# Two-layer network: three token-mixing branches, then a routed 32-expert feed-forward layer

A Trainium2 kernel in Tile, and a series of changes to it. Each change is traced through the code, then its result is given.

Each layer mixes tokens in three branches, adds a residual, normalizes, routes 256 tokens to two of 32 experts each, and sums the expert outputs into four PSUM tiles `po`. The experts after the first four are ranked by token count; each owns one to three blocks of 32 slots, and one-hot matrices gather blocks of eight into `xg` and scatter the results back through `st`. Per expert, `hidden` fills `g2`, `turn_g` transposes it into `gT`, and `project` writes `yh` and `yl`; tokens beyond the blocks go through `spilled`. Expert weight tiles come by DMA into 21 slots of four rings, handed out by `room` in a fixed order. Tile derives all semaphores from tile accesses and slots, and runtime `If` blocks skip empty blocks.

## The inputs

The reference program's inputs, by name, type and shape:

~~~text
x: float32 [1, 256, 1024]
positions: int32 [1, 256]
w_in: float32 [2, 1024, 7680]
conv_w: float32 [2, 31, 512]
conv_b: float32 [2, 512]
conv_ln_g: float32 [2, 512]
conv_ln_b: float32 [2, 512]
da_lambda: float32 [2, 4, 64]
da_norm_g: float32 [2, 128]
hg_lb: float32 [2, 512]
hg_norm_g: float32 [2, 128]
w_branch: float32 [2, 3, 512, 1024]
b_gate: float32 [2, 3, 1024]
w_out: float32 [2, 1024, 1024]
ln1_g: float32 [2, 1024]
ln1_b: float32 [2, 1024]
router_group: float32 [2, 1024, 4]
router_group_b: float32 [2, 4]
router_expert: float32 [2, 4, 1024, 8]
router_expert_b: float32 [2, 4, 8]
exp_w1: float32 [2, 32, 1024, 512]
exp_w3: float32 [2, 32, 1024, 512]
exp_w2: float32 [2, 32, 512, 1024]
ln2_g: float32 [2, 1024]
ln2_b: float32 [2, 1024]
~~~

## The kernel

This version passes the check below. Parts that the changes do not touch are left out, as marked.

~~~python
import math
from contextlib import ExitStack, nullcontext
import numpy as np
import concourse.bass as bass
import concourse.tile as tile
from concourse import mybir
from concourse._compat import with_exitstack
F32 = mybir.dt.float32
F32R = mybir.dt.float32r
BF16 = mybir.dt.bfloat16
I32 = mybir.dt.int32
U32 = mybir.dt.uint32
AF = mybir.ActivationFunctionType
OP = mybir.AluOpType
AX = mybir.AxisListType
ENG = mybir.EngineType
PSUM = bass.MemoryType.PSUM
DEPTH = 2
NE = 32
STATIC = 4
GROUPS = [(8, 9), (10, 11), (12, 13), (0, 15), (14, 16, 17), (1, 18), (2, 19), (3, 20), (4, 27), (5, 26), (6, 25),
          (7, 21, 22), (23, 24)]
ORDER = [r for g in GROUPS for r in g]
def width(e):
    if e < STATIC:
        return 2
    r = ORDER[e - STATIC]
    return 3 if r < 7 else 2 if r < 15 else 1
FIRST = np.cumsum([0] + [width(e) for e in range(NE)]).tolist()
NB = 4 * (len(GROUPS) + STATIC // 2)
NS = NB - 2 * STATIC
OWNER = [e for e in range(NE) for _ in range(width(e))]
ALPHA = (2 * DEPTH) ** 0.25
EPS = 1e-5
KC = 31
RING_A = 5
RING_B = 8
RING_C = 5
RING_D = 3
RING_ORDER = "BBBBBBBBCCCCCAAAAADDD"
CONV_LOW = 1500
SPLIT_HIGH = 500
OUT_HIGH = 40
X1_HIGH = 200
W2_LOW = 0
SORT_LOW = 0
BEHIND = 7
RT_HIGH = 100
HG_LOW = -300
CV_LOW = 300
AT_LOW = 300
SHARE = (1, 2, 3)
SHARES = [1] * 15
CM = [0, 1, 5, 6, 9, 10, 11, 12, 13, 14]
TM = [2, 3, 4, 7, 8]
INV_FREQ = [1.0, 0.1939227432012558, 0.03760603070259094, 0.007292664609849453,
            0.0014142135623842478, 0.00027424818836152554, 5.3182957344688475e-05,
            1.0313385246263351e-05]
C_W, C_B, C_LG, C_LB, C_N = 0, 124, 128, 132, 136
G_B, G_LN, G_N = 0, 24, 56
F_UP = 363 + 32 + 2 * 52
R_LAM, R_DAG, R_HGG, R_RB = 0, 256, 384, 512
R_N = 548
def spill(e):
    return e < STATIC or 512 // (ORDER[e - STATIC] + 1) > 32 * width(e)
# ... lines 66 to 75 left out
def _lay(inputs):
    g = {k: np.asarray(v) for k, v in inputs.items()}
    L = DEPTH
# ... lines 79 to 90 left out
    def chan(v, n):
        return v.reshape(L, n, 128).transpose(0, 2, 1)
# ... lines 93 to 126 left out
NAMES = ("x", "xT", "pos", "w_cm", "w_tm", "w_br", "w_out", "w1", "w3", "w2", "conv", "chan", "hg_lb", "lnp",
         "rows", "wr", "c_sum", "c_lev", "c_f")
def bc(ap, shape):
    return ap.to_broadcast(shape)
def rowbc(ap_row, n):
    return bass.AP(tensor=ap_row.tensor, offset=ap_row.offset, ap=[[0, 128], [1, n]])
@with_exitstack
def kernel_body(ctx: ExitStack, tc: tile.TileContext, *aps, layers=DEPTH, experts=NE, dbg=None):
    nc = tc.nc
    A = dict(zip(NAMES, aps))
    out = aps[len(NAMES)]
    V, S, T, G = nc.vector, nc.scalar, nc.tensor, nc.gpsimd
    def probe(name, ap):
        if dbg is not None and name in dbg:
            nc.gpsimd.dma_start(dbg[name], ap)
    cp = ctx.enter_context(tc.tile_pool(name="const", bufs=1))
    ring_a = ctx.enter_context(tc.tile_pool(name="ring_a", bufs=RING_A))
    sm = ctx.enter_context(tc.tile_pool(name="small", bufs=2))
    lc = ctx.enter_context(tc.tile_pool(name="lc", bufs=1))
    behind = [None]
    def wload(src, first=None):
        src = src.rearrange("p a b -> p (a b)")
        ps = []
        for i in range(2):
            w = first
            if i > 0 or first is None:
                w = ring_a.tile([128, 2048], F32, name="wa")
                behind[0] = nc.sync.dma_start(w, src[:, 2048 * i:2048 * i + 2048])
            ps.append(w)
        return ps
    x = cp.tile([128, 2, 1024], F32, name="x")
    cf = cp.tile([128, F_UP], F32, name="cf")
# ... lines 159 to 166 left out
    spread = cp.tile([128, 128], F32, name="spread")
    which = cp.tile([128, 4], F32, name="which")
    cub = cp.tile([128, 2, 128], BF16, name="cub")
    upperb, onesb = cub[:, 0, :], cub[:, 1, :]
    cos = cp.tile([128, 2, 8], F32, name="cos")
    sin = cp.tile([128, 2, 8], F32, name="sin")
    lbA = cp.tile([128, 4], F32, name="lbA")
    lbC = cp.tile([128, 4], F32, name="lbC")
    lbM = cp.tile([128, 4], F32, name="lbM")
    posi = cp.tile([128, 2], I32, name="posi")
    hlb = cp.tile([128, DEPTH, 4], F32, name="hlb")
    def rsqrt(dst, v, n, pool):
        ve = pool.tile([128, n], F32, name=f"rv{n}", bufs=2)
        V.tensor_scalar(ve, v, EPS, None, op0=OP.add)
        ti = pool.tile([128, n], I32, name=f"ri{n}", bufs=2)
        V.tensor_scalar(ti, ve.bitcast(I32), 1, None, op0=OP.logical_shift_right)
        y = pool.tile([128, n], F32, name=f"ry{n}", bufs=2)
        V.tensor_scalar(y.bitcast(I32), ti, -1, 0x5F3759DF, op0=OP.mult, op1=OP.add)
        for it in range(2):
            w = pool.tile([128, n], F32, name=f"rw{n}", bufs=2)
            u = pool.tile([128, n], F32, name=f"ru{n}", bufs=2)
# ... lines 188 to 197 left out
            y2 = pool.tile([128, n], F32, name=f"ry{n}", bufs=2)
# ... lines 199 to 205 left out
    def tables(rp):
        MAGIC = 12582912.0
        sh = [128, 2, 8]
        posf = rp.tile([128, 2], F32, name="posf")
        V.tensor_copy(posf, posi)
        ang = rp.tile(sh, F32, name="ang")
        V.tensor_tensor(ang, bc(posf.unsqueeze(2), sh), bc(cf[:, None, 192:200], sh), op=OP.mult)
        n = rp.tile(sh, F32, name="n")
# ... lines 214 to 216 left out
        nh = rp.tile(sh, F32, name="nh")
# ... lines 218 to 221 left out
        nl = rp.tile(sh, F32, name="nl")
# ... lines 223 to 230 left out
        for p in parts:
            for nn in (nh, nl):
                r2 = rp.tile(sh, F32, name="r2", bufs=2)
# ... lines 234 to 236 left out
        rc = rp.tile(sh, F32, name="rc")
        V.tensor_scalar(rc, r, -lim, lim, op0=OP.max, op1=OP.min)
        S.activation(sin, rc, AF.Sin)
        hs = rp.tile(sh, F32, name="hs")
# ... lines 241 to 245 left out
        mx = rp.tile([128, 4], F32, name="mx")
        V.tensor_max(mx, hlb[:, 0, :], hlb[:, 1, :])
        e0 = rp.tile([128, 2, 4], F32, name="e0")
        V.tensor_sub(e0, hlb, bc(mx[:, None, :], [128, 2, 4]))
        S.activation(e0, e0, AF.Exp)
        sm_ = rp.tile([128, 4], F32, name="sm_")
# ... lines 252 to 254 left out
        lbv = rp.tile([128, 4], F32, name="lbv")
# ... lines 256 to 258 left out
        for src, dst in ((lbv, lbA), (lbM, lbC)):
            z = rp.tile([128, 4], F32, name="z", bufs=2)
            V.tensor_scalar(z, src, 0.0, -1.0e30, op0=OP.is_le, op1=OP.mult)
            c = rp.tile([128, 4], F32, name="c", bufs=2)
# ... lines 263 to 265 left out
    def ln_stats(st, tb, half):
        V.bn_stats(st[:, tb, half, :], x[:, tb, 512 * half:512 * half + 512])
    def ln_scales(st, tb):
        mv = sm.tile([128, 2], F32, name=f"lnmv{tb}")
        V.bn_aggr(mv, st[:, tb])
        rs = sm.tile([128, 1], F32, name=f"lnrs{tb}")
        rsqrt(rs, mv[:, 1:2], 1, sm)
        return mv[:, 0:1], rs
    def normalize(tb, mean, rs, eng):
        if eng is S:
            nm = sm.tile([128, 1], F32, name="nm")
            V.scalar_tensor_tensor(nm, mean, -1.0, rs, op0=OP.mult, op1=OP.mult)
        for h in range(2):
            xv = x[:, tb, 512 * h:512 * h + 512]
            if eng is S:
                S.activation(xv, xv, AF.Identity, bias=nm, scale=rs)
            else:
                V.tensor_scalar(xv, xv, mean, rs, op0=OP.subtract, op1=OP.mult)
    def affine(dst, g, b, eng, scale=1.0):
        for tb in range(2):
            for c in (slice(0, 512), slice(512, 1024)):
                eng.tensor_mul(dst[:, tb, c], x[:, tb, c], g[:, 0, c])
                eng.tensor_add(dst[:, tb, c], dst[:, tb, c], b[:, 0, c])
                if scale != 1.0:
                    eng.tensor_scalar(dst[:, tb, c], dst[:, tb, c], scale, None, op0=OP.mult)
    def split(hi, lo, src):
        S.copy(hi, src)
        V.tensor_sub(lo, src, hi)
    for l in range(layers):
        lin = 0.8 - 0.6 * math.exp(-0.3 * l)
        if l > 0:
            lnc = lc.tile([128, 32], F32, name="lnc")
            nc.sync.dma_start(lnc, A["chan"][l - 1][:, G_LN:G_LN + 32])
        ch = lc.tile([128, G_N], F32, name="ch")
        lam = lc.tile([128, 1], F32, name="lam")
        wsum = lc.tile([128, 72], F32, name="wsum")
        left = ExitStack()
        right = ExitStack()
        sp = left.enter_context(tc.tile_pool(name="sp", bufs=4, reuse_waits="tile"))
        xp = left.enter_context(tc.tile_pool(name="xp", bufs=1, reuse_waits="tile"))
        pmm = left.enter_context(tc.tile_pool(name="pmm", bufs=2, space=PSUM, reuse_waits="tile"))
        p1 = left.enter_context(tc.tile_pool(name="p1", bufs=3, space=PSUM, reuse_waits="tile"))
        wk = right.enter_context(tc.tile_pool(name="wk", bufs=1, side="right", reuse_waits="tile"))
        def T4(shape, dt=F32):
            return wk.tile(shape, dt, name="t4", bufs=3)
        def P1(shape):
            return p1.tile(shape, F32, name="p1")
        def PC(shape):
            return p1.tile(shape, F32, name="pc", bufs=1)
        xh = xp.tile([128, 8, 256], F32R, name="xh")
        xl = xp.tile([128, 8, 256], F32R, name="xl")
        wr = xp.tile([128, 8, 36], F32, name="wr")
        row = wk.tile([128, R_N], F32, name="row")
        first = None
        if l == 0:
            src = A["w_cm"][0, CM.index(1)].rearrange("p a b -> p (a b)")
            first = ring_a.tile([128, 2048], F32, name="wa")
# ... lines 323 to 348 left out
        def wsplit(wv, dst=None, high=SPLIT_HIGH):
            if dst is None:
                hi = sp.tile([128, 512], F32R, name="whi")
                lo = sp.tile([128, 512], F32R, name="wlo")
# ... lines 353 to 358 left out
            return hi, lo
        def mm3(ps, a, b, first, last):
            (ah, al), (bh, bl) = a, b
            T.matmul(ps, ah, bh, start=first, stop=False)
            T.matmul(ps, ah, bl, start=False, stop=False)
            T.matmul(ps, al, bh, start=False, stop=last)
        def chunk_cm(c):
# ... lines 366 to 368 left out
            ps = pmm.tile([128, 4, 256], F32, name="mm")
# ... lines 370 to 380 left out
        def mm_tm(ps, wp, k, tb, ah, al):
            tt = slice(128 * tb, 128 * tb + 128)
            mm3(ps, (ah[:, k, tt], al[:, k, tt]), wp, k == 0, k == 7)
        def chunk_tm(src, ah, al, high=SPLIT_HIGH, c=None):
# ... lines 385 to 387 left out
            ps = pmm.tile([128, 2, 512], F32, name="mm")
# ... lines 389 to 397 left out
            def matmul(*a, **k):
                with tc.high_priority(offset=-low[0]):
                    T.matmul(*a, **k)
            @staticmethod
            def transpose(*a, **k):
                with tc.high_priority(offset=-low[0]):
                    T.transpose(*a, **k)
        yT = [xp.tile([128, 4, 256], F32, name=f"yT{n}") for n in range(3)]
        yl = xp.tile([128, 4, 256], F32R, name="yl")
        merged = xp.tile([128, 8, 256], F32, name="merged")
        def rms_rsqrt(po):
            ssq = wk.tile([128, 4], F32, name="ssq", bufs=2)
# ... lines 410 to 413 left out
            rs = wk.tile([128, 4], F32, name="rs4", bufs=2)
            rsqrt(rs, ssq, 4, wk)
            return rs
        def to_yT(n, y, tb):
            pt = P1([128, 4, 128])
            for h in range(4):
                T.transpose(pt[:, h, :], y[:, h, :], ident)
            S.copy(yT[n][:, :, 128 * tb:128 * tb + 128], pt)
        cw = wk.tile([128, C_N], F32, name="cw")
        nc.sync.dma_start(cw, A["conv"][l])
        V.tensor_scalar(cw[:, C_W:C_W + 4 * KC], cw[:, C_W:C_W + 4 * KC], 0.5, None, op0=OP.mult)
        u = wk.tile([128, 4, 286], F32, name="u")
        G.memset(u[:, :, 0:30], 0.0)
        yc = wk.tile([128, 4, 256], F32, name="yc")
# ... lines 428 to 447 left out
        A4 = wk.tile([128, 4, 1024], F32, name="A4")
# ... lines 449 to 474 left out
        lth = wk.tile([128, 2, 512], F32R, name="v")
# ... lines 476 to 484 left out
        masks = wk.tile([128, 256], F32, name="masks")
# ... lines 486 to 499 left out
        csum = wk.tile([128, 1152], F32R, name="csum")
        clev = wk.tile([128, 7, 128], F32, name="clev")
        cst = wk.tile([128, 1152], F32, name="E", bufs=2)
# ... lines 503 to 508 left out
        if l == 0:
            nc.sync.dma_start(posi, A["pos"])
            nc.sync.dma_start(hlb, A["hg_lb"])
            upper = wk.tile([128, 128], F32, name="ytok")
# ... lines 513 to 524 left out
        if l == 0:
            nc.sync.dma_start(x, A["x"].rearrange("b p d -> p b d"))
            with tc.tile_pool(name="rot", bufs=1, side="right") as rp:
# ... lines 528 to 534 left out
        att = [wk.tile([128, 4, 128], F32, name=f"att{tb}") for tb in range(2)]
# ... lines 536 to 541 left out
        def half_of(t, lv, s):
            t = t.rearrange("p h (n s i) -> p h n s i", s=2, i=64 >> lv)[:, :, :, s, :]
            return t[:, :, 0, :] if lv == 0 else t[:, :, :, 0] if lv == 6 else t
        ax = None
        for part in (1, 0):
            E = []
            for tb in range(2):
                ts = slice(128 * tb, 128 * tb + 128)
                et = wk.tile([128, 4, 512], F32, name="E", bufs=2)
# ... lines 551 to 588 left out
        for tb in range(2):
# ... lines 590 to 596 left out
            y = wk.tile([128, 4, 128], F32, name="ytok")
# ... lines 598 to 612 left out
        vv = wk.tile([128, 2], F32, name="cvv", bufs=2)
        V.tensor_scalar(vv, pv, 1.0 / 512, None, op0=OP.mult)
        rs = wk.tile([128, 2], F32, name="crs", bufs=2)
# ... lines 616 to 627 left out
        lms = wk.tile([128, 2], F32, name="lms", bufs=2)
        lmt = wk.tile([128, 64], F32, name="ytok")
# ... lines 630 to 636 left out
        A4 = wk.tile([128, 4, 1024], F32, name="A4")
        qkt = wk.tile([128, 2, 2, 512], F32, name="qk")
        qk = [qkt[:, i] for i in range(2)]
        qkT = [A4[:, i, :].rearrange("p (h t) -> p h t", h=4) for i in range(2)]
        for i, c in enumerate((2, 3)):
# ... lines 642 to 646 left out
            m1, m2 = (wk.tile([128, 2, 8, 8], F32, name=n_) for n_ in ("m1", "m2"))
# ... lines 648 to 663 left out
        va = wk.tile([128, 2, 512], F32, name="va")
        S.copy(va, pva)
        for tb in range(2):
            nk = 128 * (tb + 1)
            po = P1([128, 4, 128])
            for half in range(2):
                pr = wk.tile([128, 2, 2, nk], F32, name="E", bufs=2)
                su = wk.tile([128, 2, 2], F32, name="asu", bufs=2)
# ... lines 672 to 677 left out
                for sub in range(2):
                    ps = pss[sub]
                    V.tensor_add(ps[:, :, nk - 128:nk], ps[:, :, nk - 128:nk], bc(negm[:, None, :], [128, 2, 128]))
                    mx = wk.tile([128, 2], F32, name="amx", bufs=2)
# ... lines 682 to 686 left out
                r2 = wk.tile([128, 2], F32, name="ar2", bufs=2)
# ... lines 688 to 705 left out
            y = wk.tile([128, 4, 128], F32, name="ytok")
# ... lines 707 to 713 left out
        for step, n in enumerate((2, 0, 1)):
            share[0] = SHARE[step]
            if step == 1 and l > 0:
                gb = [xp.tile([128, 1, 1024], F32, name=n_) for n_ in ("yh", "yl")]
# ... lines 718 to 720 left out
            gt = xp.tile([128, 8, 256], F32, name="gt", bufs=2)
# ... lines 722 to 726 left out
            yh = xp.tile([128, 4, 256], F32R, name="yh")
            if step > 0:
                yl = xp.tile([128, 4, 256], F32R, name="yl")
            split(yh, yl, yT[n])
            w = wload(A["w_br"][l, n])
            for half in range(2):
                ps = pmm.tile([128, 4, 256], F32, name="mm")
# ... lines 734 to 752 left out
        st = sm.tile([128, 2, 2, 6], F32, name="lnst")
        wh = [xp.tile([128, 2, 512], F32R, name=n) for n in ("yT2", "yT0")]
        wl = [xp.tile([128, 2, 512], F32R, name="yT1"),
              xp.tile([128, 4, 512], F32R, name="gt", bufs=2)[:, 0:2, :]]
        xT = xp.tile([128, 8, 256], F32, name="merged")
        lg, gp = lc.tile([128, 2, 36], F32, name="lg"), lc.tile([128, 2, 8], F32, name="gp")
        gm, em = lc.tile([128, 2, 8], F32, name="gm"), lc.tile([128, 2, 8], F32, name="em")
        gi, ei = lc.tile([128, 2, 8], U32, name="gi"), lc.tile([128, 2, 8], U32, name="ei")
        ml = lc.tile([128, 2, 36], F32, name="ml")
        M, Mb = lc.tile([128, 2, 2, 32], F32, name="M"), lc.tile([128, 2, 32], BF16, name="Mb")
        code, cntf = lc.tile([128, 2, 32], F32, name="code"), lc.tile([128, 32], F32, name="cntf")
        cnt0 = lc.tile([1, STATIC], I32, name="cnt0")
        num, kcol, rank = (lc.tile([32, 1], F32, name=n) for n in ("num", "kcol", "rank"))
        krow, perm = (lc.tile([32, 32], F32, name=n) for n in ("krow", "perm"))
        cnt, who = lc.tile([1, 33], I32, name="cnt"), lc.tile([1, 32], I32, name="who")
        permb, over = lc.tile([32, NS], F32, name="permb"), lc.tile([1, 33], F32, name="over")
        G.memset(gp, -3.0e38)
        def residual(ps, tb, half):
            xv = x[:, tb, 512 * half:512 * half + 512]
            V.scalar_tensor_tensor(xv, xv, ALPHA, ps, op0=OP.mult, op1=OP.add)
            ln_stats(st, tb, half)
# ... lines 774 to 779 left out
        def route(tb):
            PR = (PC, P1)[tb]
            raw_T(tb, 1)
            pl = PR([36, 128])
            for k in range(8):
                T.matmul(pl, wr[:, k, :], xT[:, k, 128 * tb:128 * tb + 128], start=k == 0, stop=k == 7)
            mean, rs = ln_scales(st, tb)
            nrs = sm.tile([128, 1], F32, name="nrs")
            V.tensor_scalar(nrs, rs, -1.0, None, op0=OP.mult)
            lgT = sp.tile([36, 128], F32, name="whi")
            S.copy(lgT, pl)
            pl = PR([128, 36])
            T.transpose(pl, lgT, ident[0:36, 0:36])
            V.scalar_tensor_tensor(ml[:, tb], wsum[:, 0:36], mean, pl, op0=OP.mult, op1=OP.subtract)
            V.scalar_tensor_tensor(gp[:, tb, 0:4], ml[:, tb, 0:4], nrs, wsum[:, 36:40], op0=OP.mult, op1=OP.add)
            V.scalar_tensor_tensor(lg[:, tb], ml[:, tb], nrs, wsum[:, 36:72], op0=OP.mult, op1=OP.add)
            V.max(out=gm[:, tb, :], in_=gp[:, tb, :])
            V.max_index(gi[:, tb, :], gm[:, tb, :], gp[:, tb, :])
            V.tensor_tensor(ml[:, tb, 0:32], group, bc(gi[:, tb, 0:1], [128, 32]), op=OP.not_equal)
            V.scalar_tensor_tensor(ml[:, tb, 0:32], ml[:, tb, 0:32], -3.0e38, lg[:, tb, 4:36], op0=OP.mult, op1=OP.add)
            V.max(out=em[:, tb, :], in_=ml[:, tb, 0:32])
            V.max_index(ei[:, tb, :], em[:, tb, :], ml[:, tb, 0:32])
            for j in range(2):
                V.tensor_tensor(M[:, j, tb], iota, bc(ei[:, tb, j:j + 1], [128, 32]), op=OP.is_equal)
            V.tensor_add(Mb[:, tb], M[:, 0, tb], M[:, 1, tb])
            pp = PR([128, 2, 32])
            if tb == 1:
                T.matmul(pp[:, 0, :], onesb, Mb[:, 0, :], start=True, stop=False)
            T.matmul(pp[:, 0, :], upperb, Mb[:, tb, :], start=tb == 0, stop=True)
            V.scalar_tensor_tensor(code[:, tb], pp[:, 0, :], -1000.0, Mb[:, tb], op0=OP.add, op1=OP.mult)
            if tb == 1:
                for i in range(2):
                    T.matmul(pp[:, 1, :], onesb, Mb[:, i, :], start=i == 0, stop=i == 1)
                V.tensor_copy(cntf, pp[:, 1, :])
                V.tensor_copy(cnt0, cntf[0:1, 0:STATIC])
            return mean, rs
        def sort():
            pk = P1([128, 3, 32])
            for tb in range(2):
                T.matmul(pk[0:32, 0, 0:1], Mb[:, tb, :], onesb[:, 0:1], start=tb == 0, stop=tb == 1)
            V.tensor_copy(num, pk[0:32, 0, 0:1])
            V.scalar_tensor_tensor(kcol, num, keymc, keybc, op0=OP.mult, op1=OP.add)
            V.tensor_mul(krow, cntf[0:32, :], keym)
            V.tensor_add(krow, krow, keyb)
            V.tensor_scalar(krow, krow, kcol, None, op0=OP.is_gt)
            V.tensor_reduce(rank, krow, axis=AX.X, op=OP.add)
            V.tensor_scalar(perm, place, rank, None, op0=OP.is_equal)
            for i, c in enumerate((num, numc)):
                T.matmul(pk[0:1, 1 + i, :], c, perm, start=True, stop=True)
            V.tensor_copy(who, pk[0:1, 2, :])
            V.tensor_copy(cnt[:, 0:32], pk[0:1, 1, :])
            V.tensor_scalar(permb, own, rank, None, op0=OP.is_equal)
            V.tensor_sub(over[:, 0:32], pk[0:1, 1, :], hold)
            V.tensor_reduce(over[:, 32:33], over[:, 0:32], axis=AX.X, op=OP.max)
            V.tensor_copy(cnt[:, 32:33], over[:, 32:33])
# ... lines 835 to 840 left out
        for tb in range(2):
            ps = pmm.tile([128, 512], F32, name="mm")
            for i, k in enumerate(range(8)):
                if tb == 0:
                    o = 512 * (k % 4)
                    early = (wh[i // 2][:, i % 2, :], wl[i // 2][:, i % 2, :]) if i < 4 else None
                    wp[k] = wsplit(w[k // 4][:, o:o + 512], early, OUT_HIGH)
                with tc.high_priority(offset=-W2_LOW * tb):
                    tt = slice(128 * tb, 128 * tb + 128)
                    mm3(ps, (xh[:, k, tt], xl[:, k, tt]), wp[k], i == 0, i == 7)
            residual(ps, tb, 1)
            with tc.high_priority(offset=RT_HIGH * (1 - tb)):
                normalize(tb, *route(tb), eng=(V, S)[tb])
        with tc.high_priority(offset=-SORT_LOW):
            sort()
        left.close()
        left = ExitStack()
        ring_b = left.enter_context(tc.tile_pool(name="ring_b", bufs=RING_B, side="right", reuse_waits="tile"))
        ring_c = left.enter_context(tc.tile_pool(name="ring_c", bufs=RING_C, side="right", reuse_waits="tile"))
        ring_d = left.enter_context(tc.tile_pool(name="ring_d", bufs=RING_D, side="right", reuse_waits="tile"))
        rings = {"A": (ring_a, "wa"), "B": (ring_b, "wb"), "C": (ring_c, "wc"), "D": (ring_d, "wd")}
        ep = left.enter_context(tc.tile_pool(name="ep", bufs=1, reuse_waits="tile"))
        ew = left.enter_context(tc.tile_pool(name="ew", bufs=2, reuse_waits="tile"))
        pq = left.enter_context(tc.tile_pool(name="pq", bufs=1, space=PSUM, reuse_waits="tile"))
# ... lines 865 to 869 left out
        def room():
            pool, name = rings[RING_ORDER[turns[0] % len(RING_ORDER)]]
            turns[0] += 1
            return pool.tile([128, 2048], F32, name=name)
        def rows_of(which):
            gb = room().rearrange("p (i d) -> p i d", i=2)
            for i in range(2):
                nc.sync.dma_start(gb[:, i, :], rowbc(A["lnp"][l, 2 * which + i], 1024))
            return gb
        def take(e, m, i):
            w = room()
            loaded.setdefault(e, ([None] * 2, [None] * 2, [None] * 2))[m][i] = w
            return e, m, i, w
        def fetch(e, m, i, w, n=None):
            src = A[("w1", "w3", "w2")[m]][l]
            if m == 2 and e == experts - 1:
                src = src.rearrange("e p f c -> p e f c")[:, bass.ds(n, 1), :, 512 * i:512 * i + 512]
                for p in range(2):
                    f = slice(2 * p, 2 * p + 2)
                    nc.sync.dma_start(w.rearrange("p (e f c) -> p e f c", e=1, f=4)[:, :, f], src[:, :, f])
                return
            src = src.rearrange("e p a b -> p e (a b)")
            src = src[:, e:e + 1] if n is None else src[:, bass.ds(n, 1)]
            parts = 2 if e == experts - 1 else 1
            for p in range(parts):
                c = 2048 // parts
                nc.sync.dma_start(w[:, c * p:c * p + c].unsqueeze(1), src[:, :, 2048 * i + c * p:2048 * i + c * p + c])
        ahead = [p for g in groups for p in g]
        for i, _ in enumerate(RING_ORDER):
            with tc.issue_after(behind[0].ins) if i >= BEHIND else nullcontext():
                fetch(*take(*ahead.pop(0)))
        def PB(tag, shape, bufs):
            return pq.tile(shape, F32, name=tag, bufs=bufs)
        x1 = [[ep.tile([128, 1024], F32R, name=n) for n in ("yh", "yl")]]
        x1b = ew.tile([128, 2, 1024], F32R, name="xg")
        x1.append([x1b[:, i] for i in range(2)])
        g2 = ep.tile([128, 2, 256], F32, name="g")
        gT = ep.tile([128, 3, 2, 64], F32, name="gT")
        listed = ep.tile([128, 2, 2, NS], F32, name="listed")
        comb = ep.tile([128, 2, 32], F32, name="comb")
        code_s, comb_s = listed[:, 0], listed[:, 1]
        for tb in range(2):
            with tc.high_priority(offset=X1_HIGH if tb == 0 else 0):
                for h in range(2):
                    c = slice(512 * h, 512 * h + 512)
                    S.copy(x1[tb][0][:, c], x[:, tb, c])
                    (G, (G, V)[tb])[h].tensor_sub(x1[tb][1][:, c], x[:, tb, c], x1[tb][0][:, c])
        def affine_g(dst, src, k):
            g, b = ch[:, G_LN + k:G_LN + k + 1], ch[:, G_LN + 8 + k:G_LN + 9 + k]
            if k % 2:
                return S.activation(dst, src, AF.Identity, bias=b, scale=g)
            return V.tensor_scalar(dst, src, g, b, op0=OP.mult, op1=OP.add)
        def gather(xg, gt, n):
            step = 512 // n
            for d0 in range(0, 8, step):
                pg = PB(("gt", "y")[d0 // step % 2], [128, step, n], 1)
                for d in range(step):
                    c = slice(128 * (d0 + d), 128 * (d0 + d) + 128)
                    for tb in range(2):
                        mm = T.matmul(pg[:, d, :], x[:, tb, c], gt[:, tb, :], start=tb == 0, stop=tb == 1)
                done = [affine_g(xg[:, d0 + d, :], pg[:, d, :], d0 + d) for d in range(step)]
            return [i.ins for i in (mm, *done[-2:])]
        def slots(gt, tb, n=256):
            V.tensor_tensor(gt[:, tb, 0:n].rearrange("p (b s) -> p b s", s=32), bc(slot[:, None, 0:32], [128, n // 32, 32]),
                            bc(code_s[:, tb, b0 - 8:b0 - 8 + n // 32].unsqueeze(2), [128, n // 32, 32]), op=OP.is_equal)
        def weigh(ws, gt, of, n=2):
            gf = gt.bitcast(F32) if gt.dtype == F32R else gt
            pw = PB("gt", [128, n, 4], 1)
            for i in range(n):
                for tb in range(2):
                    T.matmul(pw[:, i, :], gf[:, tb, 128 * i:128 * i + 128], of(tb, i), start=tb == 0, stop=tb == 1)
            wm = ew.tile([128, 2, 4], F32, name="wm", bufs=1)
            V.tensor_mul(wm[:, 0:n], pw, bc(which[:, None, :], [128, n, 4]))
            pw = PB("gt", [128, n, 4], 1)
            T.matmul(pw, spread, wm[:, 0:n], start=True, stop=True)
            S.copy(ws[:, 0:n], pw)
        def turn(gt, n=2):
            gf = gt.bitcast(F32) if gt.dtype == F32R else gt
            pt = PB("gt", [128, n, 2, 128], 1)
            for i in range(n):
                for tb in range(2):
                    T.transpose(pt[:, i, tb, :], gf[:, tb, 128 * i:128 * i + 128], ident)
            st = ew.tile([128, 2, 2, 128], F32R, name="st")
            S.copy(st[:, 0:n], pt)
            return st
        gt = ew.tile([128, 2, 256], F32R, name="gt4", bufs=1)
        xg_next = ew.tile([128, 8, 256], F32, name="xg")
        pg = [PB(tag, [128, 2, 256], n) for tag, n in (("h", 2), ("h", 2), ("y", 1), ("gt", 1))]
        po = [[PB(f"po{half}{tb}", [128, 512], 1) for tb in range(2)] for half in range(2)]
        none = ep.tile([128, 128], BF16, name="none")
        G.memset(none, 0.0)
        for tb in range(2):
            V.tensor_tensor(gt[:, tb].rearrange("p (e s) -> p e s", s=64), bc(slot[:, None, :], [128, 4, 64]),
                            bc(code[:, tb, 0:4].unsqueeze(2), [128, 4, 64]), op=OP.is_equal)
            for k in range(8):
                c = slice(128 * k, 128 * k + 128)
                for i, xv in enumerate(x1[tb]):
                    T.matmul(pg[k // 2][:, k % 2, :], xv[:, c], gt[:, tb, :],
                             start=tb == 0 and i == 0 and k % 2 == 0, stop=tb == 1 and i == 1 and k % 2 == 1)
        for p in (*po[0], *po[1]):
            T.matmul(p.rearrange("p (a b) -> p a b", b=128), none, bc(none[:, None, :], [128, 4, 128]), start=True, stop=False)
        for k in range(8):
            affine_g(xg_next[:, k, :], pg[k // 2][:, k % 2, :], k)
        yh, yl = (ep.tile([128, 1024], F32R, name=n) for n in ("yh", "yl"))
        gd = ep.tile([128, 2, 4], F32, name="gd")
        V.tensor_sub(gd, lg[:, :, 0:4], bc(gm[:, :, 0:1], [128, 2, 4]))
        S.activation(gd, gd, AF.Exp)
        gsum = ep.tile([128, 2], F32, name="gsum")
        V.tensor_reduce(gsum, gd, axis=AX.X, op=OP.add)
        wt = ep.tile([128, 2, 3], F32, name="wt")
# ... lines 980 to 989 left out
        ws_next = ew.tile([128, 2, 4], F32, name="ws")
        def swiglu(g, p1_, p3_, ws, parts=1):
            n = g.shape[1] // parts
            for i in range(parts):
                c = slice(n * i, n * (i + 1))
                S.activation(g[:, c], p1_[:, c], AF.Tanh, scale=0.5)
                V.scalar_tensor_tensor(g[:, c], g[:, c], 1.0, p1_[:, c], op0=OP.add, op1=OP.mult)
                V.scalar_tensor_tensor(g[:, c], g[:, c], ws, p3_[:, c], op0=OP.mult, op1=OP.mult)
# ... lines 998 to 1004 left out
        def mm_hidden(pa, pb, xs, W, ks):
            for k in ks:
                o = slice(512 * (k % 4), 512 * (k % 4) + 512)
                T.matmul(pa, xs(k), W[0][k // 4][:, o], start=k == 0, stop=k == 7)
                T.matmul(pb, xs(k), W[1][k // 4][:, o], start=k == 0, stop=k == 7)
        def mm_out(pa, pb, gT, W):
            for f in range(4):
                w = W[2][f // 2]
                o = 1024 * (f % 2)
                T.matmul(pa, gT[:, f, :], w[:, o:o + 512], start=f == 0, stop=f == 3)
                T.matmul(pb, gT[:, f, :], w[:, o + 512:o + 1024], start=f == 0, stop=f == 3)
        for g in (yh.bitcast(F32), yl.bitcast(F32)):
            G.memset(g, 0.0)
        turned = []
        def lists():
            pt = PB("gt", [32, 2, 2, 128], 1)
            for i, src in enumerate((code, comb)):
                for tb in range(2):
                    T.transpose(pt[:, i, tb, :], src[:, tb, :], ident)
            turned.append(ew.tile([32, 2, 2, 128], F32, name="gt4", bufs=1))
            S.copy(turned[0], pt)
# ... lines 1026 to 1032 left out
        def scatter(st):
            for half in range(2):
                hv = slice(512 * half, 512 * half + 512)
                for tb in range(2):
                    T.matmul(po[half][tb], st[:, tb, :], yh[:, hv], start=False, stop=False)
                    T.matmul(po[half][tb], st[:, tb, :], yl[:, hv], start=False, stop=False)
        regs = {}
        def tokens(e, n):
            _, v = nc.values_load_multi_w_load_instructions(
                cnt0[0:1, 0:n] if e < STATIC else cnt[0:1, e:e + n], min_val=0, max_val=256,
                engines=[ENG.PE, ENG.DVE, ENG.Activation])
            regs.update(zip(range(e, e + n), v))
        def extra(W, code_of, comb_of, base):
            g1 = ew.tile([128, 2, 64], F32, name="og", bufs=1)
            for tb in range(2):
                V.tensor_scalar(g1[:, tb, :], slot, float(base), code_of(tb), op0=OP.add, op1=OP.is_equal)
            def T2(shape):
                return ew.tile(shape, F32, name="ov", bufs=1)
            xo = T2([128, 8, 64])
            gather(xo, g1, 64)
            w = ew.tile([64, 1], F32, name="wso", bufs=1)
            pw = PB("gt", [64, 1], 1)
            for tb in range(2):
                T.matmul(pw, g1[:, tb, :], comb_of(tb), start=tb == 0, stop=tb == 1)
            S.copy(w, pw)
            ps = PB("h", [128, 512], 2)
            mm_hidden(ps[0:64], ps[64:128], lambda k: xo[:, k, :], W, range(8))
            g = T2([64, 512])
            swiglu(g, ps[0:64], ps[64:128], w)
            gt = ew.tile([128, 4, 64], F32, name="sto", bufs=1)
            transpose_g(gt, g)
            ps = PB("y", [128, 512], 1)
            pa, pb = ps[0:64, :], ps[64:128, :]
            mm_out(pa, pb, gt, W)
            pt = PB("gt", [64, 2, 128], 1)
            for tb in range(2):
                T.transpose(pt[:, tb, :], g1[:, tb, :], ident)
            st = ew.tile([64, 2, 128], F32, name="sto", bufs=1)
            S.copy(st, pt)
            for half, src in enumerate((pa, pb)):
                y = T2([64, 512])
                S.copy(y, src)
                for tb in range(2):
                    T.matmul(po[half][tb], st[:, tb, :], y, start=False, stop=False)
        def spilled():
            ws_ = [room() for _ in range(6)]
            W = [ws_[0:2], ws_[2:4], ws_[4:6]]
            engines = [ENG.PE, ENG.DVE, ENG.Activation, ENG.SP]
            n = nc.values_load(cnt[0:1, 32:33], min_val=-1000, max_val=256, engines=engines)
            with tc.If(n > 0, preferred_fallthrough_block=False):
                for e in range(experts):
                    if not spill(e):
                        continue
                    held = 32 * width(e)
                    most = 256 if e < STATIC else min(256, 512 // (ORDER[e - STATIC] + 1))
                    n = nc.values_load(cnt[0:1, e:e + 1], min_val=0, max_val=256, engines=engines)
                    with tc.If(n > held, preferred_fallthrough_block=False):
                        i = nc.values_load(who[0:1, e:e + 1], min_val=0, max_val=NE - 1, engines=[ENG.SP])
                        for m in range(3):
                            for p in range(2):
                                fetch(0, m, p, W[m][p], i)
                        if e < STATIC:
                            of = [lambda tb, t=t: t[:, tb, e:e + 1] for t in (code, comb)]
                        else:
                            b = FIRST[e] - 8
                            of = [lambda tb, t=t: t[:, tb, b:b + 1] for t in (code_s, comb_s)]
                        extra(W, *of, held)
                        for base in range(held + 64, most, 64):
                            with tc.If(n > base, preferred_fallthrough_block=False):
                                extra(W, *of, base)
        def blocks(e, what, b=0):
            with tc.If(regs[e] > 32 * b, preferred_fallthrough_block=True) if b > 0 or e >= STATIC else nullcontext():
                what(b)
                if b + 1 < width(e):
                    blocks(e, what, b + 1)
        def place_of(b):
            return slice(64 * (b % 2), 64 * (b % 2) + 64), b // 2
        def hidden(e):
            W = loaded[e]
            def block(b):
                xg, ws = lists_of[(FIRST[e] + b) // 8]
                j = (FIRST[e] + b) % 8
                ps = PB("h", [128, 256], 2)
                for k in range(8):
                    for q in range(4):
                        f = 512 * (k % 4) + 256 * (q % 2)
                        T.matmul(ps[32 * q:32 * q + 32, :], xg[:, k, 32 * j:32 * j + 32], W[q // 2][k // 4][:, f:f + 256],
                                 start=k == 0, stop=k == 7)
                o, i = place_of(b)
                swiglu(g2[o, i], ps[0:64], ps[64:128], ws[o, j // 4, j % 4:j % 4 + 1])
            blocks(e, block)
        def split_y(parts, o, n):
            for p, c in parts:
                S.copy(yh[o:o + n, c], p)
            for p, c in parts:
                V.tensor_sub(yl[o:o + n, c], p, yh[o:o + n, c])
        def project(e):
            W = loaded[e][2]
            def block(b):
                o = 32 * ((FIRST[e] + b) % 4)
                ps = PB("y", [128, 256], 1)
                for f in range(4):
                    s = 32 * (f // 2)
                    for q in range(4):
                        c = 1024 * (f % 2) + 256 * q
                        T.matmul(ps[32 * q:32 * q + 32, :], gT[:, b, f % 2, s:s + 32], W[f // 2][:, c:c + 256],
                                 start=f == 0, stop=f == 3)
                split_y([(ps[32 * q:32 * q + 32, :], slice(256 * q, 256 * q + 256)) for q in range(4)], o, 32)
            blocks(e, block)
        sts, sizes_sp = {}, {}
        def turn_g(e):
            def block(b):
                o, i = place_of(b)
                pt = PB("gt", [128, 2, 64], 1)
                for f in range(2):
                    T.transpose(pt[:, f, :], g2[o, i, 128 * f:128 * f + 128], ident[o, o])
                S.copy(gT[:, b], pt)
            blocks(e, block)
        def between(e):
            if e == 0:
                weigh(ws_next, gt, lambda tb, i: bc(comb[:, tb, 2 * i:2 * i + 2].unsqueeze(2), [128, 2, 2]))
            if e > 1 and FIRST[e - 1] % 4 == 0:
                scatter(sts[FIRST[e - 1] // 4 - 1])
            if e > 0:
                turn_g(e - 1)
            if e == experts - 2:
                for half in range(2):
                    for tb in range(2):
                        T.matmul(po[half][tb], ident, x[:, tb, 512 * half:512 * half + 512], start=False, stop=False)
        lists_of = {0: (xg_next, ws_next)}
        tokens(0, STATIC)
        last = experts - 1
        for e in range(experts):
            if e == last:
                turn_g(e - 1)
                project(e - 1)
            else:
                between(e)
            hidden(e)
# ... lines 1172 to 1175 left out
            if e == 1:
                arrange()
            if 0 < e < last:
                project(e - 1)
            if e == last - 1:
                scatter(sts[NB // 4 - 2])
            b0 = 8 * len(lists_of)
            if b0 < NB and OWNER[b0] == e + 2:
                n = min(8, NB - b0) // 4
                gt = ew.tile([128, 2, 256], F32, name="gt4", bufs=1)
                for tb in range(2):
                    slots(gt, tb, 128 * n)
                xg_next = ew.tile([128, 8, 256], F32, name="xg")
                with ExitStack() as after:
                    for ins in gather(xg_next[:, :, 0:128 * n], gt[:, :, 0:128 * n], 128 * n):
                        after.enter_context(tc.issue_after(ins))
                    end = next((i for i in range(e + 2, experts) if FIRST[i] >= b0 + 8), experts)
                    tokens(e + 2, end - e - 2)
                ws_next = ew.tile([128, 2, 4], F32, name="ws")
                weigh(ws_next, gt, lambda tb, i: comb_s[:, tb, b0 - 8 + 4 * i:b0 - 4 + 4 * i], n)
                lists_of[b0 // 8] = xg_next, ws_next
                st = turn(gt, n)
                for i in range(n):
                    sts[b0 // 4 + i] = st[:, i]
            if e == experts - 7:
                spilled()
            pieces = []
            while ahead and ahead[0] in [p for g in groups[:e + 4] for p in g]:
                pieces.append(ahead.pop(0))
            for d in dict.fromkeys(p[0] for p in pieces):
                ws_ = [take(*p) for p in pieces if p[0] == d]
                if d < STATIC:
                    for w in ws_:
                        fetch(*w)
                    continue
                if d not in sizes_sp:
                    sizes_sp[d] = nc.values_load(cnt[0:1, d:d + 1], min_val=0, max_val=256, engines=[ENG.SP])
                with tc.If(sizes_sp[d] > 0, preferred_fallthrough_block=True):
                    n = nc.values_load(who[0:1, d:d + 1], min_val=0, max_val=NE - 1, engines=[ENG.SP])
                    for w in ws_:
                        fetch(*w, n)
            if e == experts - 4:
                gb = rows_of(0)
                affine(x, gb[:, 0:1], gb[:, 1:2], G, ALPHA)
        if l == layers - 1:
            gb = rows_of(1)
        st = sm.tile([128, 2, 2, 6], F32, name="lnst")
        ov = out.rearrange("b (t p) d -> p (b t) d", p=128)
        o = 32 * (FIRST[last] % 4)
        lst = sts[NB // 4 - 1]
        for half in range(2):
            ps = PB("h", [128, 512], 2) if half == 0 else PB("y", [128, 512], 1)
            if half == 0:
                turn_g(last)
            with tc.If(regs[last] > 0, preferred_fallthrough_block=True):
                for f in range(4):
                    s = 32 * (f // 2)
                    for q in range(4):
                        c = 512 * f + 128 * q
                        T.matmul(ps[32 * q:32 * q + 32, 0:128], gT[:, 0, f % 2, s:s + 32],
                                 loaded[last][2][half][:, c:c + 128], start=f == 0, stop=f == 3)
                split_y([(ps[32 * q:32 * q + 32, 0:128], slice(512 * half + 128 * q, 512 * half + 128 * q + 128))
                         for q in range(4)], o, 32)
            hv = slice(512 * half, 512 * half + 512)
            for tb in range(2):
                T.matmul(po[half][tb], lst[:, tb, :], yh[:, hv], start=False, stop=False)
                T.matmul(po[half][tb], lst[:, tb, :], yl[:, hv], start=False, stop=True)
                V.bn_stats(st[:, tb, half, :], po[half][tb])
        mv, rs = sm.tile([128, 2, 2], F32, name="lnmv"), sm.tile([128, 2], F32, name="lnrs")
        for tb in range(2):
            V.bn_aggr(mv[:, tb], st[:, tb])
        rsqrt(rs, mv[:, :, 1], 2, sm)
        if l < layers - 1:
            nm = sm.tile([128, 1], F32, name="nm")
# ... lines 1250 to 1262 left out
_INS = ("x", "positions", "w_in", "conv_w", "conv_b", "conv_ln_g", "conv_ln_b", "da_lambda", "da_norm_g",
        "hg_lb", "hg_norm_g", "w_branch", "b_gate", "w_out", "ln1_g", "ln1_b", "router_group",
        "router_group_b", "router_expert", "router_expert_b", "exp_w1", "exp_w3", "exp_w2", "ln2_g", "ln2_b")
def kernel(**inputs):
# ... lines 1267 to 1271 left out
    for name in NAMES:
        a = laid[name]
        arrays[f"in_{name}_dram"] = a
        args.append(nc.dram_tensor(f"in_{name}_dram", a.shape, mybir.dt.from_np(a.dtype), kind="ExternalInput").ap())
    args.append(nc.dram_tensor("out_0_dram", (1, 256, 1024), F32, kind="ExternalOutput").ap())
# ... lines 1277 to 1281 left out
~~~

## The check

Each version is built for the chip and then run in the instruction-level simulator with its race detector on. The run must end, and the outputs must be finite and agree with the reference within bounds. A version can fail by a data race (a PSUM bank conflict among them), a semaphore race, a deadlock, NaN or inf, wrong values, a read of memory that it has not written, or a refusal by the build. The simulator fills memory that was never written with NaN and refuses most reads of bytes that still belong to an earlier tile. Tile gives a tile its slot at its first write; tiles of one tag take their slots in the order in which the code first writes them, while other ready work may be reordered; a deadlock over slots is found when the kernel is built.

## Change 1, to the kernel above

~~~diff
--- before.py
+++ after.py
@@ -904,7 +904,7 @@
         x1b = ew.tile([128, 2, 1024], F32R, name="xg")
         x1.append([x1b[:, i] for i in range(2)])
         g2 = ep.tile([128, 2, 256], F32, name="g")
-        gT = ep.tile([128, 3, 2, 64], F32, name="gT")
+        gT = ep.tile([128, 2, 2, 128], F32, name="gT")
         listed = ep.tile([128, 2, 2, NS], F32, name="listed")
         comb = ep.tile([128, 2, 32], F32, name="comb")
         code_s, comb_s = listed[:, 0], listed[:, 1]
@@ -922,7 +922,8 @@
         def gather(xg, gt, n):
             step = 512 // n
             for d0 in range(0, 8, step):
-                pg = PB(("gt", "y")[d0 // step % 2], [128, step, n], 1)
+                tag = ("gt", "h", "y", "h")[d0 // step % 4]
+                pg = PB(tag, [128, step, n], 1 + (tag == "h"))
                 for d in range(step):
                     c = slice(128 * (d0 + d), 128 * (d0 + d) + 128)
                     for tb in range(2):
@@ -1013,7 +1014,7 @@
                 o = 1024 * (f % 2)
                 T.matmul(pa, gT[:, f, :], w[:, o:o + 512], start=f == 0, stop=f == 3)
                 T.matmul(pb, gT[:, f, :], w[:, o + 512:o + 1024], start=f == 0, stop=f == 3)
-        for g in (yh.bitcast(F32), yl.bitcast(F32)):
+        for g in (g2, yh.bitcast(F32), yl.bitcast(F32)):
             G.memset(g, 0.0)
         turned = []
         def lists():
@@ -1043,7 +1044,7 @@
                 engines=[ENG.PE, ENG.DVE, ENG.Activation])
             regs.update(zip(range(e, e + n), v))
         def extra(W, code_of, comb_of, base):
-            g1 = ew.tile([128, 2, 64], F32, name="og", bufs=1)
+            g1 = ew.tile([128, 2, 64], F32, name="gt4", bufs=1)
             for tb in range(2):
                 V.tensor_scalar(g1[:, tb, :], slot, float(base), code_of(tb), op0=OP.add, op1=OP.is_equal)
             def T2(shape):
@@ -1128,26 +1129,26 @@
                 V.tensor_sub(yl[o:o + n, c], p, yh[o:o + n, c])
         def project(e):
             W = loaded[e][2]
+            py = PB("y", [128, 2, 256], 1)
             def block(b):
                 o = 32 * ((FIRST[e] + b) % 4)
-                ps = PB("y", [128, 256], 1)
+                ps = py[:, b % 2]
                 for f in range(4):
-                    s = 32 * (f // 2)
+                    s = 64 * (b % 2) + 32 * (f // 2)
                     for q in range(4):
                         c = 1024 * (f % 2) + 256 * q
-                        T.matmul(ps[32 * q:32 * q + 32, :], gT[:, b, f % 2, s:s + 32], W[f // 2][:, c:c + 256],
+                        T.matmul(ps[32 * q:32 * q + 32, :], gT[:, b // 2, f % 2, s:s + 32], W[f // 2][:, c:c + 256],
                                  start=f == 0, stop=f == 3)
                 split_y([(ps[32 * q:32 * q + 32, :], slice(256 * q, 256 * q + 256)) for q in range(4)], o, 32)
             blocks(e, block)
         sts, sizes_sp = {}, {}
         def turn_g(e):
-            def block(b):
-                o, i = place_of(b)
-                pt = PB("gt", [128, 2, 64], 1)
+            n = (width(e) + 1) // 2
+            pt = PB("gt", [128, n, 2, 128], 1)
+            for i in range(n):
                 for f in range(2):
-                    T.transpose(pt[:, f, :], g2[o, i, 128 * f:128 * f + 128], ident[o, o])
-                S.copy(gT[:, b], pt)
-            blocks(e, block)
+                    T.transpose(pt[:, i, f, :], g2[:, i, 128 * f:128 * f + 128], ident)
+            S.copy(gT[:, 0:n], pt)
         def between(e):
             if e == 0:
                 weigh(ws_next, gt, lambda tb, i: bc(comb[:, tb, 2 * i:2 * i + 2].unsqueeze(2), [128, 2, 2]))
@@ -1189,8 +1190,8 @@
                 with ExitStack() as after:
                     for ins in gather(xg_next[:, :, 0:128 * n], gt[:, :, 0:128 * n], 128 * n):
                         after.enter_context(tc.issue_after(ins))
-                    end = next((i for i in range(e + 2, experts) if FIRST[i] >= b0 + 8), experts)
-                    tokens(e + 2, end - e - 2)
+                    end = next((i for i in range(OWNER[b0], experts) if FIRST[i] >= b0 + 8), experts)
+                    tokens(OWNER[b0], end - OWNER[b0])
                 ws_next = ew.tile([128, 2, 4], F32, name="ws")
                 weigh(ws_next, gt, lambda tb, i: comb_s[:, tb, b0 - 8 + 4 * i:b0 - 4 + 4 * i], n)
                 lists_of[b0 // 8] = xg_next, ws_next
~~~

The change repacks `gT` for whole-tile transposes in `turn_g`, zeroes `g2` first, spreads `gather` over more PSUM tags, gives `project` one `py` tile, moves `g1` to tag `gt4`, and starts `tokens` at `OWNER[b0]`. Two things are to be checked: whether every row of `g2` that `turn_g` transposes has been written, and whether the `gt4` slot is free of live readers when `extra` first writes `g1`.

`g2` is [128, 2, 256], and `G.memset(g, 0.0)` covers it before the expert loop. `hidden` writes 64 rows per block: blocks 0 and 1 fill plane 0, block 2 only rows 0:64 of plane 1. `turn_g` transposes all 128 rows of `(width(e) + 1) // 2` planes, so at width 3 it also reads rows 64:128 of plane 1, which no block writes. The memset has written them, and rows of skipped blocks hold zeros or an earlier expert's finite values. `project` reads `gT[:, b // 2, f % 2, s:s + 32]` with `s = 64 * (b % 2) + 32 * (f // 2)`, exactly block b's columns.

Tag `gt4` has one slot of 2 KiB; `g1` needs 512 bytes. When `spilled` stands at e = 25, the newest `gt4` tile is the `gt` of the list b0 = 48, built at e = 23 because `OWNER[48]` is 25. Its readers `gather`, `weigh` and `turn` all stand in iteration 23, so `g1` waits only for earlier work. The next `gt`, at e = 28, waits for `g1`'s readers. `gT` grows by 512 bytes and the dropped tag `og` frees 512, so the pools still fit.

Verdict: it passes the check.

Result: the version passed the check.

## Change 2, on top of change 1

~~~diff
--- before.py
+++ after.py
@@ -922,7 +922,7 @@
         def gather(xg, gt, n):
             step = 512 // n
             for d0 in range(0, 8, step):
-                tag = ("gt", "h", "y", "h")[d0 // step % 4]
+                tag = ("gt", "h", "h", "y")[d0 // step % 4]
                 pg = PB(tag, [128, step, n], 1 + (tag == "h"))
                 for d in range(step):
                     c = slice(128 * (d0 + d), 128 * (d0 + d) + 128)
@@ -1129,10 +1129,9 @@
                 V.tensor_sub(yl[o:o + n, c], p, yh[o:o + n, c])
         def project(e):
             W = loaded[e][2]
-            py = PB("y", [128, 2, 256], 1)
             def block(b):
                 o = 32 * ((FIRST[e] + b) % 4)
-                ps = py[:, b % 2]
+                ps = PB("h", [128, 256], 2) if b == 1 else PB("y", [128, 256], 1)
                 for f in range(4):
                     s = 64 * (b % 2) + 32 * (f // 2)
                     for q in range(4):
@@ -1148,28 +1147,29 @@
             for i in range(n):
                 for f in range(2):
                     T.transpose(pt[:, i, f, :], g2[:, i, 128 * f:128 * f + 128], ident)
-            S.copy(gT[:, 0:n], pt)
+            return S.copy(gT[:, 0:n], pt)
         def between(e):
             if e == 0:
                 weigh(ws_next, gt, lambda tb, i: bc(comb[:, tb, 2 * i:2 * i + 2].unsqueeze(2), [128, 2, 2]))
             if e > 1 and FIRST[e - 1] % 4 == 0:
                 scatter(sts[FIRST[e - 1] // 4 - 1])
-            if e > 0:
-                turn_g(e - 1)
             if e == experts - 2:
                 for half in range(2):
                     for tb in range(2):
                         T.matmul(po[half][tb], ident, x[:, tb, 512 * half:512 * half + 512], start=False, stop=False)
+            return turn_g(e - 1) if e > 0 else None
         lists_of = {0: (xg_next, ws_next)}
         tokens(0, STATIC)
         last = experts - 1
         for e in range(experts):
+            turned_g = None
             if e == last:
                 turn_g(e - 1)
                 project(e - 1)
             else:
-                between(e)
-            hidden(e)
+                turned_g = between(e)
+            with nullcontext() if turned_g is None else tc.issue_after(turned_g.ins):
+                hidden(e)
             if e == 0:
                 st = turn(gt)
                 sts[0], sts[1] = st[:, 0], st[:, 1]
@@ -1181,7 +1181,7 @@
             if e == last - 1:
                 scatter(sts[NB // 4 - 2])
             b0 = 8 * len(lists_of)
-            if b0 < NB and OWNER[b0] == e + 2:
+            if b0 < NB and (OWNER[b0] == e + 2 or b0 == NB - 4 and e == experts - 6):
                 n = min(8, NB - b0) // 4
                 gt = ew.tile([128, 2, 256], F32, name="gt4", bufs=1)
                 for tb in range(2):
@@ -1215,7 +1215,7 @@
                     n = nc.values_load(who[0:1, d:d + 1], min_val=0, max_val=NE - 1, engines=[ENG.SP])
                     for w in ws_:
                         fetch(*w, n)
-            if e == experts - 4:
+            if e == experts - 6:
                 gb = rows_of(0)
                 affine(x, gb[:, 0:1], gb[:, 1:2], G, ALPHA)
         if l == layers - 1:
~~~

The change reorders PSUM tags in `gather` and `project`, moves `turn_g` to the end of `between`, queues the Scalar instructions of `hidden` behind its copy, and brings the last list and `affine` forward to `experts - 6`. Two things are to be checked: whether every `gather` that needs the unscaled `x` reads it before `affine` writes it, and whether the last list's `xg` and `st` tiles find slots whose earlier readers precede them.

After the list b0 = 48 is built at e = 23, `lists_of` has seven entries, so b0 is 56, which is `NB - 4` with NB = 60. At e = 26 the added condition builds this list. Its `gather` matmuls read `x[:, tb, c]`, and `affine` stands below it in the same iteration. `spilled`, whose `extra` also gathers, stands at e = 25. Afterwards b0 is 64 and `b0 < NB` ends the building. Tile makes the writes of `affine` wait for matmuls that read the same bytes, so every gather reads unscaled `x`; the `ident` matmuls of `between(30)`, which need the scaled rows, follow.

Tags `xg` and `st` have two slots each, so the last list takes the slots of the list b0 = 40. Blocks 40 to 47 belong to experts 21 to 24, and `hidden(24)` is the last reader of that `xg`. Its `st` gives `sts[10]` and `sts[11]`. `scatter` reads them in `between(24)` and `between(26)`, since `FIRST[23]` is 44 and `FIRST[25]` is 48. Iteration 26 calls `between` before it builds the list, so both slots are released by earlier code.

Verdict: it passes the check.

Result: the version passed the check.

## Change 3, on top of change 2

~~~diff
--- before.py
+++ after.py
@@ -802,7 +802,8 @@
             for j in range(2):
                 V.tensor_tensor(M[:, j, tb], iota, bc(ei[:, tb, j:j + 1], [128, 32]), op=OP.is_equal)
             V.tensor_add(Mb[:, tb], M[:, 0, tb], M[:, 1, tb])
-            pp = PR([128, 2, 32])
+            return mean, rs
+        def listing(tb, pp):
             if tb == 1:
                 T.matmul(pp[:, 0, :], onesb, Mb[:, 0, :], start=True, stop=False)
             T.matmul(pp[:, 0, :], upperb, Mb[:, tb, :], start=tb == 0, stop=True)
@@ -812,9 +813,7 @@
                     T.matmul(pp[:, 1, :], onesb, Mb[:, i, :], start=i == 0, stop=i == 1)
                 V.tensor_copy(cntf, pp[:, 1, :])
                 V.tensor_copy(cnt0, cntf[0:1, 0:STATIC])
-            return mean, rs
-        def sort():
-            pk = P1([128, 3, 32])
+        def sort(pk):
             for tb in range(2):
                 T.matmul(pk[0:32, 0, 0:1], Mb[:, tb, :], onesb[:, 0:1], start=tb == 0, stop=tb == 1)
             V.tensor_copy(num, pk[0:32, 0, 0:1])
@@ -850,9 +849,10 @@
                     mm3(ps, (xh[:, k, tt], xl[:, k, tt]), wp[k], i == 0, i == 7)
             residual(ps, tb, 1)
             with tc.high_priority(offset=RT_HIGH * (1 - tb)):
-                normalize(tb, *route(tb), eng=(V, S)[tb])
-        with tc.high_priority(offset=-SORT_LOW):
-            sort()
+                found = route(tb)
+                if tb == 0:
+                    listing(0, PC([128, 2, 32]))
+                normalize(tb, *found, eng=(V, S)[tb])
         left.close()
         left = ExitStack()
         ring_b = left.enter_context(tc.tile_pool(name="ring_b", bufs=RING_B, side="right", reuse_waits="tile"))
@@ -956,17 +956,22 @@
         gt = ew.tile([128, 2, 256], F32R, name="gt4", bufs=1)
         xg_next = ew.tile([128, 8, 256], F32, name="xg")
         pg = [PB(tag, [128, 2, 256], n) for tag, n in (("h", 2), ("h", 2), ("y", 1), ("gt", 1))]
-        po = [[PB(f"po{half}{tb}", [128, 512], 1) for tb in range(2)] for half in range(2)]
-        none = ep.tile([128, 128], BF16, name="none")
-        G.memset(none, 0.0)
+        pieces_l, pieces_s = PB("po10", [128, 2, 32], 1), PB("po11", [128, 3, 32], 1)
         for tb in range(2):
             V.tensor_tensor(gt[:, tb].rearrange("p (e s) -> p e s", s=64), bc(slot[:, None, :], [128, 4, 64]),
                             bc(code[:, tb, 0:4].unsqueeze(2), [128, 4, 64]), op=OP.is_equal)
             for k in range(8):
                 c = slice(128 * k, 128 * k + 128)
                 for i, xv in enumerate(x1[tb]):
-                    T.matmul(pg[k // 2][:, k % 2, :], xv[:, c], gt[:, tb, :],
-                             start=tb == 0 and i == 0 and k % 2 == 0, stop=tb == 1 and i == 1 and k % 2 == 1)
+                    mm = T.matmul(pg[k // 2][:, k % 2, :], xv[:, c], gt[:, tb, :],
+                                  start=tb == 0 and i == 0 and k % 2 == 0, stop=tb == 1 and i == 1 and k % 2 == 1)
+            if tb == 0:
+                with tc.issue_after(mm.ins):
+                    listing(1, pieces_l)
+                    sort(pieces_s)
+        po = [[PB(f"po{half}{tb}", [128, 512], 1) for tb in range(2)] for half in range(2)]
+        none = ep.tile([128, 128], BF16, name="none")
+        G.memset(none, 0.0)
         for p in (*po[0], *po[1]):
             T.matmul(p.rearrange("p (a b) -> p a b", b=128), none, bc(none[:, None, :], [128, 4, 128]), start=True, stop=False)
         for k in range(8):
~~~

The change splits `listing` out of `route` and runs its second half and `sort` between the two token halves of the first gather, in PSUM tiles tagged `po10` and `po11`. Two things are to be checked: whether `code[:, 1]`, `cnt0` and `cnt` are written before their first readers, and whether `pieces_l` and `pieces_s` are fully read before `po` takes over their slots.

`listing(0, PC([128, 2, 32]))` writes `code[:, 0]` before the first half of the gather compares it with `slot`. `listing(1, pieces_l)` stands after the tb = 0 matmuls and before the tb = 1 comparison, and it writes `code[:, 1]` and `cnt0`; `tokens(0, STATIC)` reads `cnt0` only just before the expert loop. `sort(pieces_s)` writes `cnt` and `who`, which `values_load` reads inside that loop. The edge of `issue_after(mm.ins)` points at a tb = 0 matmul, which needs nothing from `listing(1)`, so no circle arises.

Tags `po10` and `po11` have one slot each, beside two banks of `h` and one each of `y`, `gt`, `po00` and `po01`: eight in all. The Trainium skill's PSUM page says a first matmul clears written-bits only in its own bank, so the open groups in the four `pg` tiles keep theirs. `code`, `cntf`, `num`, `who`, `cnt` and `over` are taken from the two pieces before the code first writes `po`, and Tile holds that write until these Vector reads are done. The `none` matmuls use `start=True` over all 512 columns, so `po` starts at zero whatever the pieces left.

Verdict: it passes the check.

Result: the version passed the check.

## Change 4, on top of change 1

~~~diff
--- before.py
+++ after.py
@@ -1181,7 +1181,7 @@
             if e == last - 1:
                 scatter(sts[NB // 4 - 2])
             b0 = 8 * len(lists_of)
-            if b0 < NB and OWNER[b0] == e + 2:
+            if b0 < NB and (OWNER[b0] == e + 2 or b0 == NB - 4 and e == experts - 6):
                 n = min(8, NB - b0) // 4
                 gt = ew.tile([128, 2, 256], F32, name="gt4", bufs=1)
                 for tb in range(2):
@@ -1190,8 +1190,8 @@
                 with ExitStack() as after:
                     for ins in gather(xg_next[:, :, 0:128 * n], gt[:, :, 0:128 * n], 128 * n):
                         after.enter_context(tc.issue_after(ins))
-                    end = next((i for i in range(OWNER[b0], experts) if FIRST[i] >= b0 + 8), experts)
-                    tokens(OWNER[b0], end - OWNER[b0])
+                    end = next((i for i in range(e + 2, experts) if FIRST[i] >= b0 + 8), experts)
+                    tokens(e + 2, end - e - 2)
                 ws_next = ew.tile([128, 2, 4], F32, name="ws")
                 weigh(ws_next, gt, lambda tb, i: comb_s[:, tb, b0 - 8 + 4 * i:b0 - 4 + 4 * i], n)
                 lists_of[b0 // 8] = xg_next, ws_next
@@ -1215,7 +1215,7 @@
                     n = nc.values_load(who[0:1, d:d + 1], min_val=0, max_val=NE - 1, engines=[ENG.SP])
                     for w in ws_:
                         fetch(*w, n)
-            if e == experts - 4:
+            if e == experts - 6:
                 gb = rows_of(0)
                 affine(x, gb[:, 0:1], gb[:, 1:2], G, ALPHA)
         if l == layers - 1:
~~~

The change builds the last list at `experts - 6`, moves `rows_of(0)` and `affine` to the same iteration, and starts `tokens` at `e + 2` instead of `OWNER[b0]`. Two things are to be checked: whether `tokens` leaves a valid count in `regs` for every expert still to run within the engines' registers, and whether all gathers of unscaled `x` precede the write by `affine`.

At e = 23 the list b0 = 48 calls `tokens(25, 5)`, because `FIRST[30]` is 56, so `regs` holds counts for experts 25 to 29. At e = 26 the list b0 = 56 finds no `FIRST[i]` of 64 or more, so `end` is 32 and the call is `tokens(28, 4)`. It reads `cnt[0:1, 28:32]`, which lies inside the 33 columns of `cnt`, and replaces the entries for 28 and 29 with the same counts. Experts 26 to 31 all have a count. Live at that point are 26, 27 and 28 to 31, six values; at e = 23 seven were live, 23, 24 and 25 to 29, so the peak on each engine does not rise.

`spilled` stands at e = 25, and its `extra` gathers from `x`. The list b0 = 56 gathers at e = 26, and `rows_of(0)` and `affine` stand below it in that iteration. Afterwards b0 is 64, so `b0 < NB` builds no more lists. Tile holds the writes of `affine` until the matmuls that read the same bytes of `x` are done. The `ident` matmuls of `between(30)`, which need scaled rows, come four iterations later.

Verdict: it passes the check.

Result: the version passed the check.
